# Phase network of FFN, attention mixing, gMLP and chunked RWKV layers

A Trainium2 kernel in Tile, and a series of changes to it. Each change is traced through the code, then its result is given.

The kernel keeps 256 tokens of width 1024 in SBUF as `n.x` and runs the phases of `STEPS` over them, with weights streamed by `Stream` as high and low F32R parts. The `Rwkv` phase cuts the tokens into four chunks of 64. Each `scan(c)` is a generator of three stages: the first forms `X`, the second fills half of `UV[c]`, and the third updates `ST` for c < 3 and writes 64 rows of `Y[t]`. TensorE does the products, ScalarE and VectorE empty PSUM, and `gate`, `post`, `post_T` and `outp` then turn each 128-token `Y[t]` into the output projection. Most large RWKV tiles share the 4 KiB slots of tag "s"; the framework adds the waits from each tile's reads and writes, and a slot passes on after its tile's last access.

## The kernel

This version passes the check below. Parts that the changes do not touch are left out, as marked.

~~~python
import math
from contextlib import ExitStack
import numpy as np
import concourse.bass as bass
import concourse.tile as tile
from concourse import mybir
from concourse.masks import make_identity
from concourse._compat import with_exitstack
F32 = mybir.dt.float32
F32R = mybir.dt.float32r
BF16 = mybir.dt.bfloat16
AF = mybir.ActivationFunctionType
ALU = mybir.AluOpType
AX = mybir.AxisListType
P = 128
D = 1024
S = 256
FF = 2816
L = 2
EPS = 1e-6
def _cols(a):
    a = np.asarray(a).reshape(-1)
    return a.reshape(-1, P).T
def _zero_half(a, half):
    out = np.zeros((P, 1), a.dtype)
    out[half * 64:half * 64 + 64, 0] = a
    return out
# ... lines 28 to 49 left out
_VSHAPES = {
# ... lines 51 to 55 left out
def _vec_offsets():
    off, n = {}, 0
    for name, a in _vec_parts({k: np.zeros(s, np.float32) for k, s in _VSHAPES.items()}):
        assert a.shape[0] == P, (name, a.shape)
        off[name] = n
        n += a.shape[1]
    return off, n
VO, NV = _vec_offsets()
# ... lines 64 to 82 left out
class Stream:
    def __init__(self, net, ahead):
        self.net, self.ahead, self.todo, self.done, self.place = net, ahead, [], 0, {}
        self.native, self.stop = set(), None
    def add(self, *srcs):
        self.todo.append(srcs)
        return len(self.todo) - 1
    def _load(self, i):
        n, nc = self.net, self.net.nc
        srcs = self.todo[i]
        raw = n.wp.tile([P, 2048], F32, tag="raw", name=f"raw{i}")
# ... lines 94 to 99 left out
        for h in range(2):
            pool, th, tl, bufs = self.place.get(i, (n.wp, "whi", "wlo", n.WB))
            hi = pool.tile([P, 1024], F32R, tag=th, name=f"whi{i}_{h}", bufs=bufs)
            lo = pool.tile([P, 1024], F32R, tag=tl, name=f"wlo{i}_{h}", bufs=bufs)
# ... lines 104 to 108 left out
    def get(self, i):
        self.load(i + self.ahead)
        return self.todo[i]
    def load(self, i):
        while self.done <= min(i, len(self.todo) - 1) and self.done != self.stop:
            self._load(self.done)
            self.done += 1
    def cols(self, i, c, n=512):
        hi, lo = self.get(i)[c // 2]
        o = (c % 2) * 512
        return hi[:, o:o + n], lo[:, o:o + n] if lo is not None else None
    def rows(self, i, c, half):
        hi, lo = self.get(i)[c]
        return hi[:, half * 512:half * 512 + 512], lo[:, half * 512:half * 512 + 512]
class Net:
    WB = 6
    def __init__(self, ctx, tc, A, out):
        self.tc, self.nc, self.A, self.out = tc, tc.nc, A, out
        nc = self.nc
        self.cp = ctx.enter_context(tc.tile_pool(name="cp", bufs=1))
        self.wp = ctx.enter_context(tc.tile_pool(name="wp", bufs=3))
        self.xp = ctx.enter_context(tc.tile_pool(name="xp", bufs=1))
        self.sp = ctx.enter_context(tc.tile_pool(name="sp", bufs=4))
        self.pp = ctx.enter_context(tc.tile_pool(name="pp", bufs=4, space=bass.MemoryType.PSUM))
        self.dp = ctx.enter_context(tc.tile_pool(name="dp", bufs=1, space=bass.MemoryType.DRAM))
        self.W = Stream(self, 2)
        self.x = self.cp.tile([P, 2, D], F32, name="x")
        self.V = self.cp.tile([P, NV], F32, name="V")
        nc.sync.dma_start(out=self.x, in_=A["x"].rearrange("b (t p) d -> p (b t) d", p=P))
        nc.sync.dma_start(out=self.V, in_=A["vec"])
        self.ident = self.cp.tile([P, P], F32, name="ident")
        make_identity(nc, self.ident)
        self.mhalf = self.cp.tile([P, 8], F32, name="mhalf")
        nc.vector.memset(self.mhalf, -0.5)
        self.ones = self.cp.tile([P, P], F32, name="ones")
        nc.vector.memset(self.ones, 1.0)
    def constants(self):
        lambdas(self)
    def v(self, name, k=0):
        o = VO[name] + k
        return self.V[:, o:o + 1]
    def ps(self, shape, name, dtype=F32):
        return self.pp.tile(shape, dtype, tag="ps", name=name)
    def acc(self, shape, name):
        return self.pp.tile(shape, F32, tag="acc", name=name)
    def mm3(self, ps, xh, xl, wh, wl, start, stop, **k):
        mm = self.nc.tensor.matmul
        mm(ps, xh, wh, start=start, stop=False, **k)
        mm(ps, xh, wl, start=False, stop=False, **k)
        mm(ps, xl, wh, start=False, stop=stop, **k)
    def mm3w(self, ps, xh, xl, wh, wl, start, stop, **k):
        mm = self.nc.tensor.matmul
        mm(ps, wh, xh, start=start, stop=False, **k)
        mm(ps, wh, xl, start=False, stop=False, **k)
        mm(ps, wl, xh, start=False, stop=stop, **k)
    def rsq(self, out, ss, n, eps, post=None):
        g = self.nc.gpsimd
        w = ss.shape[-1]
        ms = self.sp.tile([P, 8], F32, tag="ms", name="ms", bufs=8)[:, :w]
        g.tensor_scalar(ms, ss, 1.0 / n, eps, ALU.mult, ALU.add)
        if post is None:
            g.tensor_tensor(out, ms, self.mhalf[:, :w], ALU.pow)
        else:
            r = self.sp.tile([P, 8], F32, tag="ms", name="msr", bufs=8)[:, :w]
            g.tensor_tensor(r, ms, self.mhalf[:, :w], ALU.pow)
            g.tensor_scalar(out, r, post, None, ALU.mult)
    def rsq2(self, out, ss, n, eps):
        g = self.nc.gpsimd
        ms = self.sp.tile([P, 8], F32, tag="ms", name="ms", bufs=8)
        g.tensor_scalar(ms[:, 0:1], ss[0], 1.0 / n, eps, ALU.mult, ALU.add)
        g.tensor_scalar(ms[:, 1:2], ss[1], 1.0 / n, ms[:, 0:1], ALU.mult, ALU.add)
        g.tensor_tensor(out, ms[:, 1:2], self.mhalf[:, 0:1], ALU.pow)
    def small(self, w, name):
        return self.sp.tile([P, w], F32, tag=f"sm{w}", name=name, bufs=12)
    def sumsq(self, src, name):
        junk = self.sp.tile([P, D], BF16, tag="junk", name="junk", bufs=1)
# ... lines 185 to 193 left out
    def xpose(self, t, gain):
        nc = self.nc
        if t == 0:
            self.XH = self.xp.tile([P, 8, S], F32R, tag="xh", name="xh")
            self.XL = self.xp.tile([P, 8, S], F32R, tag="xl", name="xl")
# ... lines 199 to 215 left out
    def xstats(self, t, rs):
        self.rsq(rs[:, t:t + 1], self.sumsq(self.x[:, t, :], f"ss{t}"), D, EPS)
    def split(self, hi, lo, src):
        self.nc.scalar.activation(hi, src, AF.Copy)
        self.nc.vector.tensor_sub(lo, src, hi.bitcast(F32))
    def bcast(self, src, n, tag, pool=None, bufs=None):
        t = (pool or self.xp).tile([P, n], F32, tag=tag, name=tag, bufs=bufs)
        self.nc.sync.dma_start(out=t, in_=src.partition_broadcast(P))
        return t
def colblock(src, r0, c0, w=512):
    return [(lambda raw: raw.rearrange("p (c n) -> p c n", c=4)[:, :, :w],
             src[r0:r0 + 512, c0:c0 + w].rearrange("(c p) n -> p c n", p=P))]
def rowblock(src, r0):
    return [(lambda raw: raw.rearrange("p (c n) -> p c n", c=2),
             src[r0:r0 + 256, :].rearrange("(c p) n -> p c n", p=P))]
class Phase:
    def __init__(self, net):
        self.net = net
        self.plan()
    def start(self, t):
        n = self.net
        if t == 0:
            self.rs = n.sp.tile([P, 2], F32, tag="rs", name="rs", bufs=3)
        n.xpose(t, self.gain)
        n.xstats(t, self.rs)
class FFN(Phase):
    def __init__(self, net, gate, up, down, gain, post=None, rms=None):
        self.gate, self.up, self.down, self.gain, self.post, self.rms = gate, up, down, gain, post, rms
        super().__init__(net)
    def plan(self):
        W = self.net.W
        self.bg, self.bu, self.bd = {}, {}, {}
        def dn(j):
            nb = 2 if j < 5 else 1
            self.bd[j] = [W.add(*rowblock(self.down, j * 512 + b * 256)) for b in range(nb)]
# ... lines 251 to 275 left out
    def run(self, mid):
        n = self.net
        nc, tc, W = n.nc, n.tc, n.W
        with tc.tile_pool(name="ffn", bufs=2) as fp:
# ... lines 280 to 287 left out
            def silu(j, t, ps):
                with tc.high_priority():
                    sg[t] = fp.tile([P, 512], F32, tag="sg", name=f"sg{j}_{t}")
                    nc.scalar.activation(sg[t], ps, AF.Silu, scale=self.rs[:, t:t + 1])
            def hmul(j, t, ps):
                with tc.high_priority():
                    w = ps.shape[-1]
                    hh[j, t] = fp.tile([P, 512], F32, tag="hh", name=f"hh{j}_{t}")
                    nc.vector.scalar_tensor_tensor(
                        hh[j, t][:, :w], ps, self.rs[:, t:t + 1], sg[t][:, :w], ALU.mult, ALU.mult)
            def trans(j, t):
                w = 4 if j < 5 else 2
                if t == 0:
                    gT[j] = [fp.tile([P, 4, S], F32R, tag=f"gT{s}", name=f"gT{s}_{j}") for s in "hl"]
# ... lines 302 to 318 left out
            for j in range(5):
                def gate(t):
                    ps = n.ps([P, 512], f"g{j}_{t}")
                    self.proj(ps, self.bg[j], t)
                    silu(j, t, ps)
                def up(t):
                    ps = n.ps([P, 512], f"u{j}_{t}")
                    self.proj(ps, self.bu[j], t)
                    hmul(j, t, ps)
# ... lines 328 to 346 left out
            for t in range(2):
                self.proj(gu[t], self.bg[5], t)
                with tc.high_priority():
                    sg[t] = fp.tile([P, 512], F32, tag="sg", name=f"sg5_{t}")
# ... lines 351 to 364 left out
            self.finish(1, gB)
    def finish(self, t, gB):
        n = self.net
        nc, tc = n.nc, n.tc
# ... lines 369 to 381 left out
class MixA(Phase):
    def __init__(self, net, l):
        self.l, self.gain = l, f"mix_norm{l}"
        self.w_in, self.w_out = net.A["w_in"][l], net.A["w_out"][l]
        super().__init__(net)
    def plan(self):
        W = self.net.W
        def cols(c0):
            return [W.add(*colblock(self.w_in, b * 512, c0)) for b in range(2)]
# ... lines 391 to 398 left out
    def run(self, mid):
# ... lines 400 to 402 left out
        with tc.tile_pool(name="mixA", bufs=1) as mp:
            YH = mp.tile([P, 8, S], F32R, name="YH")
            YL = mp.tile([P, 8, S], F32R, name="YL")
            qT = [mp.tile([P, 4, S], F32, name=f"qT{c}") for c in range(2)]
            kT = mp.tile([P, 4, S], F32, name="kT")
            vt = mp.tile([P, 2, 512], F32, name="vt")
            zp = mp.tile([P, 2, S + 30], F32, name="zp")
            up = mp.tile([P, 2, S + 16], F32, name="up")
            wg = mp.tile([P, 2, P], F32, name="wg")
            al = n.wp.tile([P, 2048], F32, tag="raw", name="al")
            nc.sync.dma_start(out=al, in_=n.A["c_alibi"].rearrange("p a b c -> p (a b c)"))
            alibi = mp.tile([P, 4, 2, S], BF16, name="alibi")
            nc.vector.tensor_copy(alibi.rearrange("p a b c -> p (a b c)"), al)
            identb = mp.tile([P, P], BF16, name="identb")
            nc.vector.tensor_copy(identb, n.ident)
            cpool = mp.tile([P, 2, S], F32, name="cpool")
            nc.sync.dma_start(out=cpool, in_=n.A["c_pool"])
            c256 = mp.tile([P, P], F32, name="c256")
# ... lines 421 to 427 left out
            def work(name):
                return mp.tile([P, 2, S + 16], F32, tag="work", name=name, bufs=6)
# ... lines 430 to 475 left out
            dg = mp.tile([P, 2, P], F32, name="dg")
# ... lines 477 to 480 left out
            rB = mp.tile([P, S], F32, name="rB")
            nc.scalar.activation(rB.rearrange("p (a b) -> p a b", a=2), rp, AF.Copy)
            rB2 = rB.unsqueeze(1).to_broadcast([P, 2, S])
            gs = mp.tile([P, 2, S], F32, name="gs")
# ... lines 485 to 488 left out
            zc = mp.tile([P, 2, S], F32, name="zc")
# ... lines 490 to 501 left out
            def conv(m):
                for _ in range(m):
                    next(taps, None)
# ... lines 505 to 517 left out
            def pool_in(m):
                for c in range(8):
                    hi, lo = W.get(self.bp)[c // 4]
                    o = (c % 4) * 256 + m * P
                    n.mm3w(pl[:, m, :], n.XH[:, c, :], n.XL[:, c, :], hi[:, o:o + P], lo[:, o:o + P],
                           c == 0, c == 7)
            dd = mp.tile([P, 2, S], F32, name="dd")
            def pool_win():
                U = up[:, :, 8:8 + S]
                nc.vector.tensor_tensor(U, pl, rB2, ALU.mult)
                N = S + 16
# ... lines 529 to 544 left out
            def s_a(t, h):
# ... lines 546 to 549 left out
                with tc.high_priority():
# ... lines 551 to 561 left out
                    a = mp.tile([P, S], F32, tag="aa", name="aa", bufs=2)
# ... lines 563 to 565 left out
            def s_b(t, h):
# ... lines 567 to 570 left out
                aT = mp.tile([P, 2, P], F32, tag="aT", name="aT", bufs=2)
# ... lines 572 to 574 left out
            def s_c(t, h):
# ... lines 576 to 579 left out
                with tc.high_priority():
# ... lines 581 to 583 left out
                    on = mp.tile([P, P], F32, tag="on", name="on", bufs=2)
# ... lines 585 to 595 left out
            ac = {}
            def outp(t, ks):
                if t not in ac:
                    ac[t] = [n.acc([P, 512], f"y{t}{h}") for h in range(2)]
                ts = slice(t * P, t * P + P)
                for k in ks:
                    for half in range(2):
                        wh, wl = W.rows(self.bo[k // 2], k % 2, half)
                        n.mm3(ac[t][half], YH[:, k, ts], YL[:, k, ts], wh, wl, k == 2, k == 1)
# ... lines 605 to 665 left out
    def update(self, t, ps):
        n = self.net
        with n.tc.high_priority():
            for h in range(2):
                xs = n.x[:, t, h * 512:h * 512 + 512]
                n.nc.vector.tensor_add(xs, xs, ps[h])
def lambdas(n):
    nc, A = n.nc, n.A
    lv = n.wp.tile([P, 2048], F32, tag="raw", name="lv")[:, :4 * L * 64].rearrange("p (a b c) -> p a b c", a=4, b=L)
# ... lines 675 to 677 left out
    sm = n.cp.tile([P, 2, L], F32, name="lsum")
    nc.vector.tensor_reduce(out=sm, in_=lv[:, 0:2], axis=AX.X, op=ALU.add)
    nc.scalar.activation(sm, sm, AF.Exp)
    lm = n.cp.tile([P, L], F32, name="lam")
# ... lines 682 to 685 left out
def rms_resid(n, t, ps, gB):
    nc = n.nc
    with n.tc.high_priority():
        tmps, ss = [], []
        for h in range(2):
            ss.append(n.sumsq(ps[h], f"fs{h}"))
            tmp = n.sp.tile([P, 512], F32, tag="rtmp", name="rtmp", bufs=2)
            nc.vector.tensor_tensor(tmp, ps[h], gB[:, h * 512:h * 512 + 512], ALU.mult)
            tmps.append(tmp)
        r = n.small(1, "frs")
        n.rsq2(r, ss, D, EPS)
        for h in range(2):
            xs = n.x[:, t, h * 512:h * 512 + 512]
            nc.vector.scalar_tensor_tensor(xs, tmps[h], r, xs, ALU.mult, ALU.add)
class Gmlp(Phase):
    def __init__(self, net, gain, rms):
        self.gain, self.rms = gain, rms
        self.w_in, self.w_out = net.A["a_w_in_2"][0], net.A["a_w_out_2"][0]
        super().__init__(net)
    def plan(self):
        W = self.net.W
# ... lines 707 to 714 left out
    def run(self, mid):
# ... lines 716 to 718 left out
        with tc.tile_pool(name="gmlp", bufs=2) as fp:
            wsT = fp.tile([P, 8, P], F32, name="wsT", bufs=1)
# ... lines 721 to 723 left out
            vv = fp.tile([P, 2, 2048], F32, name="vv", bufs=1)
            bst = fp.tile([P, 2, 4, 6], F32, name="bst", bufs=1)
            def gelu(out, ps, t, bB):
                with tc.high_priority():
                    nc.vector.scalar_tensor_tensor(out, ps, rs[:, t:t + 1], bB, ALU.mult, ALU.add)
                    nc.scalar.activation(out, out, AF.Gelu_apprx_tanh)
# ... lines 730 to 760 left out
            def trans(j, t):
                if t == 0:
                    gT[j] = [fp.tile([P, 4, S], F32R, tag=f"gT{s}", name=f"gT{s}_{j}") for s in "hl"]
# ... lines 764 to 779 left out
            for j in range(4):
                bB = n.bcast(A["a_b_in_2"][0, j * 512:j * 512 + 512], 512, "bB", pool=fp)
                up = [n.ps([P, 512], f"u{j}_{t}") for t in range(2)]
                for t in range(2):
                    self.proj(up[t], self.bu[j], t)
                    uu[j, t] = fp.tile([P, 512], F32, tag="uu", name=f"uu{j}_{t}", bufs=4)
# ... lines 786 to 802 left out
class Ple(Phase):
    def __init__(self, net, i):
        self.i, self.gain, self.rms = i, f"ng{i}_6", net.A["norm_g_2"][i, 7]
        self.wg, self.wp = net.A["ple_w_gate_2"][i], net.A["ple_w_proj_2"][i]
        super().__init__(net)
    def plan(self):
        W = self.net.W
        self.bp = W.add(*rowblock(self.wp, 0))
        self.bg = [[W.add(*colblock(self.wg, b * 512, c * 512)) for b in range(2)] for c in range(2)]
    proj = FFN.proj
    def start(self, t):
        n = self.net
        if t == 0:
            self.pH, self.pL = (n.xp.tile([P, 2, S], F32R, tag=f"p{s}", name=f"p{s}") for s in "HL")
            pT = n.sp.tile([P, 2, S], F32, tag="rtmp", name="pT", bufs=2)
# ... lines 818 to 832 left out
    def run(self, mid):
        n = self.net
        nc, tc = n.nc, n.tc
        with tc.tile_pool(name="ple", bufs=2) as fp:
            gB = n.bcast(self.rms, D, "gB", bufs=1)
            sig = [fp.tile([P, D], F32, tag="sig", name=f"sig{t}") for t in range(2)]
            for c in range(2):
                for t in range(2):
# ... lines 841 to 848 left out
                    if c:
                        rms_resid(n, t, [sig[t][:, 0:512], sig[t][:, 512:1024]], gB)
            mid()
class Rwkv(Phase):
    SLOTS = 19
    C = math.exp(-0.5)
    def __init__(self, net, gain, rms):
        self.gain, self.rms = gain, rms
        self.w_in, self.w_out = net.A["b_w_in_2"][0], net.A["b_w_out_2"][0]
        super().__init__(net)
    def plan(self):
        W = self.net.W
        def blk(i, b, c):
            return W.add(*colblock(self.w_in[i], b * 512, c * 512))
# ... lines 863 to 865 left out
        W.native |= {b for h in self.bv for b in h}
        self.bo = [W.add(*rowblock(self.w_out, b * 256)) for b in range(4)]
    def start(self, t):
        n = self.net
        nc = n.nc
        if t == 0:
            self.rs = n.sp.tile([P, 2], F32, tag="rs", name="rs", bufs=3)
        n.xstats(t, self.rs)
        if t == 0:
            self.hT = n.xp.tile([P, 8, S], F32, tag="xh", name="hT")
            self.dx = n.xp.tile([P, 8, S], F32, tag="xl", name="dx")
        hT, dx = self.hT, self.dx
        ts = slice(t * P, t * P + P)
        with n.tc.high_priority():
            dg = n.sp.tile([P, P], F32, tag="dg", name="dg", bufs=1)
# ... lines 881 to 886 left out
            for h in range(2):
                for c in range(4):
                    k = h * 4 + c
                    if h == t:
                        nc.scalar.activation(hT[:, k, ts], pts[h][:, c, :], AF.Copy, scale=n.v(self.gain, k))
                    else:
                        nc.vector.tensor_scalar(hT[:, k, ts], pts[h][:, c, :], n.v(self.gain, k), None, ALU.mult)
            for h in range(2):
                ks = slice(h * 4, h * 4 + 4)
                if t == 0:
                    nc.vector.tensor_scalar(dx[:, ks, 0:1], hT[:, ks, 0:1], -1.0, None, ALU.mult)
                    nc.vector.tensor_tensor(dx[:, ks, 1:P], hT[:, ks, :P - 1], hT[:, ks, 1:P], ALU.subtract)
                else:
                    nc.vector.tensor_tensor(dx[:, ks, P:], hT[:, ks, P - 1:S - 1], hT[:, ks, P:], ALU.subtract)
    def run(self, mid):
        with self.net.tc.tile_pool(name="rwkv", bufs=self.SLOTS) as mp:
            self._run(mid, mp)
    def _run(self, mid, mp):
        n = self.net
# ... lines 906 to 908 left out
        def slot(shape, name, dtype=F32):
            return mp.tile([P] + shape, dtype, tag="s", name=name)
        def ring(shape, name, tag="whi"):
            return n.wp.tile([P] + shape, F32, tag=tag, name=name, bufs=n.WB)
        def tmp(shape, name, tag="t"):
            return mp.tile([P] + shape, F32, tag=tag, name=name, bufs=4 if tag == "t" else 2)
        def one(shape, name, dtype=F32, p=P):
            return mp.tile([p] + shape, dtype, name=name, bufs=1)
        dma = nc.sync.dma_start
        tt_ = nc.vector.tensor_tensor
        stt = nc.vector.scalar_tensor_tensor
        act = nc.scalar.activation
        gmask = one([2, P], "gmask")
        dma(out=gmask, in_=A["c_gmask"])
# ... lines 923 to 938 left out
        E = one([4, P], "E", BF16, 24)
# ... lines 940 to 947 left out
        hT, dx = self.hT, self.dx
        def mix(i, k, out):
            stt(out, dx[:, k, :], n.v("mu", i * 8 + k), hT[:, k, :], ALU.mult, ALU.add)
        def split_slots(name):
            parts = [[slot([4, S], f"{name}{s}{h}", F32R) for s in "hl"] for h in range(2)]
            return lambda k: [a[:, k % 4, :] for a in parts[k // 4]]
        def mix_split(i, k, X):
            m = tmp([S], "mixed")
            mix(i, k, m)
            n.split(*X(k), m)
        def steps(blocks, banks, X):
            for bi, b in enumerate(blocks):
                for c in range(4):
                    k = bi * 4 + c
                    hi, lo = W.get(b)[c // 2]
                    xh, xl = X(k)
                    for m in range(4):
                        o = (c % 2) * 512 + m * P
                        n.mm3w(banks[m // 2][:, m % 2, :], xh, xl, hi[:, o:o + P], lo[:, o:o + P],
                               k == 0 and m % 2 == 0, k == 7, skip_group_check=True)
                    yield
# ... lines 969 to 973 left out
        def k_sq(h, banks):
            for b in range(2):
                for m in range(2):
                    k = h * 4 + b * 2 + m
                    sq = tmp([S], "kksq", "q")
                    with tc.high_priority():
                        act(sq, banks[b][:, m, :], AF.Square, scale=n.v("k_k", k))
                    for t in range(2):
                        mm(ssp[:, t, 2 * k:2 * k + 2], sq[:, t * P:t * P + P], heads2, start=True, stop=True)
                    if m == 1:
                        act(kr[h][:, b * 2:b * 2 + 2, :], banks[b], AF.Copy)
                    yield
        def k_rn(h):
            with tc.high_priority():
                r = n.sp.tile([P, 2, 8], F32, tag="gn", name="rn", bufs=6)
                nc.vector.tensor_scalar(r, ssp[:, :, h * 8:h * 8 + 8], 1e-24, None, ALU.max)
                rf = r.rearrange("p a b -> p (a b)")
                nc.gpsimd.tensor_tensor(rf, rf, mh, ALU.pow)
                b16 = one([2, 3, 8], f"b16{h}", BF16)
                for j in range(3):
                    nc.vector.tensor_copy(b16[:, :, j, :], r)
                    if j < 2:
                        tt_(r, r, b16[:, :, j, :], ALU.subtract)
            return b16
        def k_kk(h, b16):
# ... lines 999 to 1054 left out
        def decay(h):
            for c in range(4):
                nc.vector.tensor_tensor_scan(sg[h][:, c, :], reset, sg[h][:, c, :], 0.0, ALU.mult, ALU.add)
            p = Pt[h] = slot([4, S], f"P{h}")
            act(p, sg[h], AF.Exp, scale=-self.C)
            act(sg[h], sg[h], AF.Exp, scale=self.C)
            nc.gpsimd.tensor_copy(Pc.rearrange("p c k -> p k c")[:, h * 4:h * 4 + 4, :], p[:, :, 63::64])
        AR = {}
        BK = {}
        hi_ = lambda c: 1 - c % 2
        lo_ = lambda c: c % 2
        def pair(a, t):
            return a[:, :, t * P:t * P + P].rearrange("p k (c s) -> p k c s", s=64)
        def ab(h):
            for t in range(2):
                AR[t, h] = slot([4, 4, 64], f"AR{t}{h}")
                act(AR[t, h][:, :, 1:3, 0:1], pair(kkn[h], t)[:, :, :, 0:1], AF.Copy, scale=-1.0)
                for c in range(2):
                    stt(AR[t, h][:, :, 1 + c, 1:], pair(kkn[h], t)[:, :, c, 1:], -1.0, pair(Pt[h], t)[:, :, c, :63],
                        ALU.mult, ALU.mult)
            tt_(kkn[h], kkn[h], aa[h], ALU.mult)
            for t in range(2):
                BK[t, h] = slot([4, 4, 64], f"BK{t}{h}")
                tt_(BK[t, h][:, :, 1:3, :], pair(kkn[h], t), pair(Pi[h], t), ALU.mult)
        def k_new(h):
            for c in range(4):
                k = h * 4 + c
                act(aa[h][:, c, :], aa[h][:, c, :], AF.Identity, scale=n.v("k_a", k), bias=nka[:, k:k + 1])
            stt(kr[h], aa[h], 1.0, kr[h], ALU.add, ALU.mult)
            for t in range(2):
                tt_(BK[t, h][:, :, 0::3, :], pair(kr[h], t), pair(Pi[h], t), ALU.mult)
        def stack(a, c, k):
            return a[c // 2, k // 4][:, k % 4, (c % 2) * 2:(c % 2) * 2 + 2, :].rearrange("p a b -> p (a b)")
        bon = {}
        def r_out(h, banks):
            if h == 0:
                bon[0] = n.ps([P, 2, 16], "bon")
            for b in range(2):
                ks = slice(b * 2, b * 2 + 2)
                for t in range(2):
                    tt_(AR[t, h][:, ks, 0::3, :], pair(banks[b], t), pair(Pt[h][:, ks], t), ALU.mult)
                for m in range(2):
                    c = b * 2 + m
                    k = h * 4 + c
                    q = tmp([S], "rkq", "q")
                    stt(q, banks[b][:, m, :], n.v("r_k", k), kr[h][:, c, :], ALU.mult, ALU.mult)
                    for t in range(2):
                        mm(bon[0][:, t, 2 * k:2 * k + 2], q[:, t * P:t * P + P], heads2, start=True, stop=True)
                    yield
        W.stop = self.bo[0]
        def acc2(name):
            return [n.acc([P, 2, S], name) for _ in range(2)]
# ... lines 1107 to 1111 left out
        for i, _ in enumerate(steps(self.bk[0], kb, Xk)):
            if i > 2:
                next(wa, None)
                next(wa, None)
        sq = k_sq(0, kb)
        kb = acc2("kps")
        zz = z(0)
        for i, _ in enumerate(steps(self.bk[1], kb, Xk)):
            next(wa, None)
            next(wa, None)
            next(sq, None)
            if i == 3:
                b16 = k_rn(0)
# ... lines 1125 to 1130 left out
        rb = acc2("rps")
        sq = k_sq(1, kb)
        zz = z(1)
        gg = lora_g()
        Xv = [slot([4, S], f"v{h}") for h in range(2)]
        for i, _ in enumerate(steps(self.br[0], rb, Xr)):
            next(kk, None)
            next(zz, None)
            next(sq, None)
            if i == 1:
                decay(0)
                ab(0)
            next(gg, None)
            mix(2, i, Xv[i // 4][:, i % 4, :])
            if i == 3:
                b16 = k_rn(1)
            if i == 6:
                kk = k_kk(1, b16)
                next(kk, None)
        for _ in kk:
            pass
        for _ in gg:
            pass
        decay(1)
        ab(1)
        k_new(0)
        ro = r_out(0, rb)
        rb = acc2("rps")
        for i, _ in enumerate(steps(self.br[1], rb, Xr)):
            if i > 1:
                next(ro, None)
        for _ in ro:
            pass
        k_new(1)
        ro = r_out(1, rb)
        next(ro)
        next(ro)
        xa = n.xp.tile([P, 2, 32, 32], F32, tag="xh", name="xa")
        xb = n.xp.tile([P, 2, 32, 32], F32, tag="xl", name="xb")
# ... lines 1170 to 1172 left out
        for t in range(2):
            bank = [(n.ps if t else n.acc)([P, 8, 64], f"n{t}{p}") for p in range(2)]
            next(ro, None)
            for k in range(8):
                for c in (2 * t, 2 * t + 1):
                    o = hi_(c) * 64
                    for p in range(2):
                        hs = slice(p * 64, p * 64 + 64)
                        mm(bank[p][o:o + 64, k, :], BK[t, k // 4][hs, k % 4, 1 + c % 2, :],
                           AR[t, k // 4][hs, k % 4, 1 + c % 2, :], start=True, stop=True)
            with tc.high_priority():
                for p in range(2):
# ... lines 1185 to 1204 left out
        V = {}
        UV = {}
# ... lines 1207 to 1218 left out
        def v_stack(t):
            for c in (2 * t, 2 * t + 1):
                UV[c] = (ring if c < 2 else slot)([16, 64], f"UV{c}")
                rs = slice(lo_(c) * 64, lo_(c) * 64 + 64)
                act(UV[c][rs], V[t][rs], AF.Copy)
        def bonus(t):
            tt_(V[t], V[t], bons[:, t].unsqueeze(2).to_broadcast([P, 16, 64]), ALU.mult)
        G = {}
        def make_G(c):
            G[c] = [(ring if c < 2 else slot)([8, P], f"G{c}{p}") for p in range(2)]
            for q in range(2):
                bank = [n.ps([P, 4, P], f"g{c}{q}{p}") for p in range(2)]
                for i in range(4):
                    for p in range(2):
                        k = q * 4 + i
                        hs = slice(p * 64, p * 64 + 64)
                        mm(bank[p][:, i, :], stack(BK, c, k)[hs], stack(AR, c, k)[hs], start=True, stop=True)
                with tc.high_priority():
                  for p in range(2):
                    tt_(G[c][p][:, q * 4:q * 4 + 4, :], bank[p],
                        gmask[:, c % 2, :].unsqueeze(1).to_broadcast([P, 4, P]), ALU.mult)
        BKt = {}
        def make_BKt(c):
            BKt[c] = ring([8, P], f"BKt{c}", "wlo") if c < 2 else slot([8, P], f"BKt{c}")
            for q in range(2):
                pt = n.ps([P, 4, P], f"bkt{c}{q}")
                for i in range(4):
                    nc.tensor.transpose(pt[:, i, :], stack(BK, c, q * 4 + i), n.ident)
                copy = nc.vector.tensor_copy if c < 2 else nc.scalar.copy
                copy(BKt[c][:, q * 4:q * 4 + 4, :], pt)
        Z = {}
        def make_Z(c):
            t = c // 2
            o = hi_(c) * 64
            b1, b2 = slice(o, o + 32), slice(o + 32, o + 64)
            lane = lambda k, p: t * 16 + p * 8 + k
            with tc.high_priority():
                for b, cs, copy in ((b1, slice(0, 32), nc.scalar.copy), (b2, slice(32, 64), nc.vector.tensor_copy)):
                    copy(Z[t][b].rearrange("s (k p) t -> s p k t", p=2)[:, :, :, cs],
                         T1[b, :, t * 16:t * 16 + 16].rearrange("s t (p k) -> s p k t", p=2))
                qp = n.ps([P, 16, 32], f"zq{c}")
                for k in range(8):
                    for p in range(2):
                        mm(qp[b2, 2 * k + p, :], G[c][p][b1, k, o + 32:o + 64], T2[b1, :, lane(k, p)], start=True, stop=True)
                Q = n.sp.tile([P, 16, 32], F32, tag="rtmp", name=f"Q{c}", bufs=2)
                (nc.vector.tensor_copy if c < 2 else nc.scalar.copy)(Q[b2], qp[b2])
            yield
            with tc.high_priority():
                zp = n.ps([P, 16, 32], f"zo{c}")
                for k in range(8):
                    for p in range(2):
                        mm(zp[b1, 2 * k + p, :], Q[b2, 2 * k + p, :], T1[b2, :, lane(k, p)], start=True, stop=True)
                act(Z[t][b1, :, 32:64], zp[b1], AF.Copy)
            yield
        def scan(c):
            t, par = c // 2, c % 2
            a0, r0 = hi_(c) * 64, lo_(c) * 64
            ah, rh = slice(a0, a0 + 64), slice(r0, r0 + 64)
            xy = [n.acc([P, 8, 64], f"xy{c}{q}") for q in range(2)]
            if par == 0:
                Y[t] = slot([16, 64], f"Y{t}")
            for q in range(2):
# ... lines 1281 to 1285 left out
                for h in range(8):
                    k, p = q * 4 + h // 2, h % 2
                    mm(xy[q][ah, h, :], G[c][p][rh, k, ah], UV[c][rh, q * 8 + h, :], start=(c == 0 and h == 0), stop=True,
                       skip_group_check=True)
                with tc.high_priority():
                    act(X[ah, q * 8:q * 8 + 8, :], xy[q][ah], AF.Copy)
            yield
            for q in range(2):
                up = n.ps([P, 8, 64], f"u{c}{q}")
                for h in range(8):
                    mm(up[ah, h, :], Z[t][ah, q * 8 + h, :], X[ah, q * 8 + h, :], start=True, stop=True)
                with tc.high_priority():
                    act(UV[c][ah, q * 8:q * 8 + 8, :], up[ah], AF.Copy)
            yield
            for q in range(2):
                if c < 3:
                    sp = n.ps([P, 4, P], f"st{c}{q}")
                    for i in range(4):
                        k = q * 4 + i
                        mm(sp[:, i, :], BKt[c][:, k, :], UV[c][:, 2 * k:2 * k + 2, :].rearrange("p a b -> p (a b)"),
                           start=True, stop=True)
                    with tc.high_priority():
                        for p in range(2):
                            hs = slice(p * 64, p * 64 + 64)
                            sv = ST[hs, q * 4:q * 4 + 4, p * 64:p * 64 + 64]
                            if c:
                                tt_(sv, sp[hs, :, p * 64:p * 64 + 64], sv, ALU.add)
                            tt_(sv, sv if c else sp[hs, :, p * 64:p * 64 + 64],
                                Pc[hs, c, q * 4:q * 4 + 4].unsqueeze(2).to_broadcast([64, 4, 64]), ALU.mult)
                for h in range(8):
                    k, p = q * 4 + h // 2, h % 2
                    mm(xy[q][rh, h, :], G[c][p][:, k, rh], UV[c][:, q * 8 + h, :], start=(c == 0 and h == 0), stop=True,
                       skip_group_check=True)
                act(Y[t][rh, q * 8:q * 8 + 8, :], xy[q][rh], AF.Copy)
            yield
        gT = one([2, 2, P], "gT")
        late = {}
        def gate_load():
            late["ly"] = [n.bcast(A["b_lnx_2"][0, j], D, "s", pool=mp, bufs=self.SLOTS) for j in range(2)]
            g2 = late["g2"] = [slot([D], f"g2_{i}") for i in range(2)]
            dma(out=g2[0], in_=A["b_g2_2"][0, 0:128])
            dma(out=g2[1][0:32], in_=A["b_g2_2"][0, 128:160])
        def gate_T(t):
            gp = n.ps([P, 2, P], f"gT{t}")
            nc.tensor.transpose(gp[:, 0, :], gs[:, t, 0:128], n.ident)
            nc.tensor.transpose(gp[0:32, 1, :], gs[:, t, 128:160], n.ident)
            act(gT[:, t, 0, :], gp[:, 0, :], AF.Copy)
            act(gT[0:32, t, 1, :], gp[0:32, 1, :], AF.Copy)
        gl, c1 = {}, {}
        def gate(t):
            ly, g2 = late["ly"], late["g2"]
            gl[t] = slot([D], f"gl{t}")
            c1[t] = V[t].rearrange("p a b -> p (a b)")
            tt_(c1[t], c1[t], ly[1], ALU.add)
            for half in range(2):
                hs = slice(half * 512, half * 512 + 512)
                ps = n.ps([P, 512], f"g{t}{half}")
                mm(ps, gT[:, t, 0, :], g2[0][:, hs], start=True, stop=False)
                mm(ps, gT[0:32, t, 1, :], g2[1][0:32, hs], start=False, stop=True)
                tt_(gl[t][:, hs], ps, ly[0][:, hs], ALU.mult)
                tt_(c1[t][:, hs], ps, c1[t][:, hs], ALU.mult)
        def post(t):
            hs = [slice(q * 512, q * 512 + 512) for q in range(2)]
            y = [Y[t][:, q * 8:q * 8 + 8, :] for q in range(2)]
            yf = [Y[t].rearrange("p a b -> p (a b)")[:, h] for h in hs]
            gn = lambda nm: n.sp.tile([P, 8], F32, tag="gn", name=nm, bufs=6)
            sq, r = [], []
            with tc.high_priority():
                for q in range(2):
                    sm = gn("gsum")
                    nc.vector.tensor_reduce(out=sm, in_=y[q], axis=AX.X, op=ALU.add)
                    nc.vector.tensor_scalar(sm, sm, 1.0 / 64, None, ALU.mult)
                    tt_(y[q], y[q], sm.unsqueeze(2).to_broadcast([P, 8, 64]), ALU.subtract)
                    sq.append(n.sp.tile([P, 8, 64], F32, tag="rtmp", name=f"ysq{t}{q}", bufs=2))
                    act(sq[q], y[q], AF.Square)
                for q in range(2):
                    vr = gn("gvar")
                    nc.vector.tensor_reduce(out=vr, in_=sq[q], axis=AX.X, op=ALU.add)
                    r.append(gn("gr"))
                    n.rsq(r[q], vr, 64, 64e-5)
                    tt_(yf[q], yf[q], gl[t][:, hs[q]], ALU.mult)
                for q in range(2):
                    tt_(y[q], y[q], r[q].unsqueeze(2).to_broadcast([P, 8, 64]), ALU.mult)
                    tt_(yf[q], yf[q], c1[t][:, hs[q]], ALU.add)
        yh, yl = {}, {}
        def post_T(t):
            yf = Y[t].rearrange("p a b -> p (a b)")
            yh[t], yl[t] = (slot([8, P], f"y{s}{t}", F32R) for s in "hl")
            with tc.high_priority():
                for q in range(2):
                    pt = n.ps([P, 4, P], f"yT{t}{q}")
                    for i in range(4):
                        nc.tensor.transpose(pt[:, i, :], yf[:, (q * 4 + i) * P:(q * 4 + i) * P + P], n.ident)
                    qs = slice(q * 4, q * 4 + 4)
                    n.split(yh[t][:, qs, :], yl[t][:, qs, :], pt)
        ac = {}
        def outp(t, ks=range(8)):
            if t not in ac:
                ac[t] = [n.acc([P, 512], f"y{t}{h}") for h in range(2)]
            for k in ks:
                for half in range(2):
                    wh, wl = W.rows(self.bo[k // 2], k % 2, half)
                    n.mm3(ac[t][half], yh[t][:, k, :], yl[t][:, k, :], wh, wl, k == 0, k == 7)
        W.place = {self.bo[3]: (mp, "s", "s", self.SLOTS)}
        vp = v_proj(0)
        for _ in vp:
            next(ro, None)
        bons = one([2, 16], "bons")
        act(bons, bon[0], AF.Copy)
        vp = v_proj(1)
        for _ in vp:
            pass
        make_G(0)
        make_BKt(0)
        v_stack(0)
        xz = n.xp.tile([P, 8, S], F32, tag="xh", name="xz").rearrange("p a b -> p (a b)")
        xs = n.xp.tile([P, 8, S], F32, tag="xl", name="xs").rearrange("p a b -> p (a b)")
        for t in range(2):
            Z[t] = xz[:, t * D:t * D + D].rearrange("p (h s) -> p h s", s=64)
        X = xs[:, 0:D].rearrange("p (h i) -> p h i", i=64)
        ST = xs[:, D:2 * D].rearrange("p (k i) -> p k i", i=P)
# ... lines 1407 to 1409 left out
        Y = [None, None]
        zz = [make_Z(c) for c in range(4)]
        sc = [scan(c) for c in range(4)]
        next(zz[0])
        make_G(1)
# ... lines 1415 to 1417 left out
        W.stop = None
        next(sc[0])
        next(zz[1])
        next(sc[0])
        next(sc[0])
        make_G(2)
        v_stack(1)
        next(sc[1])
        next(zz[2])
        next(sc[1])
        next(zz[2])
        next(sc[1])
        make_G(3)
        W.load(self.bo[1])
        make_BKt(2)
        gate_T(0)
        gate_T(1)
        gate_load()
        next(sc[2])
        next(zz[3])
        next(sc[2])
        next(zz[3])
        bonus(0)
        gate(0)
        next(sc[2])
        post(0)
        W.load(self.bo[3])
        bonus(1)
        gate(1)
        next(sc[3])
        next(sc[3])
        next(sc[3])
        post(1)
        post_T(0)
        outp(0, range(6))
        post_T(1)
        outp(0, range(6, 8))
        rms_resid(n, 0, ac[0], gB)
        outp(1, range(6))
        mid()
        outp(1, range(6, 8))
        rms_resid(n, 1, ac[1], gB)
STEPS = [(k, l) for l in range(L) for k in ("ffn1", "mixA", "ffn2")] + [
    (k, i) for i in range(L) for k in ("f1", "mix", "f2", "ple")]
@with_exitstack
def tile_net(ctx: ExitStack, tc: tile.TileContext, A, out, steps=STEPS):
    nc = tc.nc
    n = Net(ctx, tc, A, out)
    def phase(kind, i):
        if kind in ("ffn1", "ffn2"):
            return FFN(n, A[f"{kind}_w_gate"][i], A[f"{kind}_w_up"][i], A[f"{kind}_w_down"][i], f"{kind}_norm{i}",
                       post=A["post_norm"][i] if kind == "ffn2" else None)
        if kind == "mixA":
            return MixA(n, i)
        if kind in ("f1", "f2"):
            j = int(kind[1]) - 1
            w = A["ffn_w13_2"][i, j]
            return FFN(n, w[:, :FF], w[:, FF:], A["ffn_w2_2"][i, j], f"ng{i}_{4 * j}", rms=A["norm_g_2"][i, 4 * j + 1])
        if kind == "mix":
            return Gmlp(n, "ng0_2", A["norm_g_2"][0, 3]) if i == 0 else Rwkv(n, "ng1_2", A["norm_g_2"][1, 3])
        return Ple(n, i)
# ... lines 1479 to 1488 left out
_INS = ["x", "ffn1_w_gate", "ffn1_w_up", "ffn1_w_down", "w_in", "pool_w", "lambda_q1", "lambda_k1", "lambda_q2",
# ... lines 1490 to 1492 left out
_OUTS = [((1, S, D), "float32")]
# ... lines 1494 to 1500 left out
def kernel(**inputs):
# ... lines 1502 to 1507 left out
    for name, a in _arrays(inputs).items():
        arrays[f"in_{name}_dram"] = a
        args[name] = nc.dram_tensor(f"in_{name}_dram", a.shape, _mybir.dt.from_np(a.dtype), kind="ExternalInput").ap()
    shape, dtype = _OUTS[0]
    out = nc.dram_tensor("out_0_dram", shape, _mybir.dt.from_np(np.dtype(dtype)), kind="ExternalOutput").ap()
# ... lines 1513 to 1517 left out
~~~

## The check

Each version is built for the chip and then run in the instruction-level simulator with its race detector on. The run must end, and the outputs must be finite and agree with the reference within bounds. A version can fail by a data race (a PSUM bank conflict among them), a semaphore race, a deadlock, NaN or inf, wrong values, a read of memory that it has not written, or a refusal by the build. The simulator fills memory that was never written with NaN and refuses most reads of bytes that still belong to an earlier tile. Tile gives a tile its slot at its first write; tiles of one tag take their slots in the order in which the code first writes them, while other ready work may be reordered; a deadlock over slots is found when the kernel is built.

## Change 1, to the kernel above

This one passes the check and is taken as given; a later change starts from it.

~~~diff
--- before.py
+++ after.py
@@ -850,7 +850,7 @@
                         rms_resid(n, t, [sig[t][:, 0:512], sig[t][:, 512:1024]], gB)
             mid()
 class Rwkv(Phase):
-    SLOTS = 19
+    SLOTS = 20
     C = math.exp(-0.5)
     def __init__(self, net, gain, rms):
         self.gain, self.rms = gain, rms
@@ -910,8 +910,8 @@
             return mp.tile([P] + shape, dtype, tag="s", name=name)
         def ring(shape, name, tag="whi"):
             return n.wp.tile([P] + shape, F32, tag=tag, name=name, bufs=n.WB)
-        def tmp(shape, name, tag="t"):
-            return mp.tile([P] + shape, F32, tag=tag, name=name, bufs=4 if tag == "t" else 2)
+        def tmp(shape, name):
+            return mp.tile([P] + shape, F32, tag="t", name=name, bufs=3)
         def one(shape, name, dtype=F32, p=P):
             return mp.tile([p] + shape, dtype, name=name, bufs=1)
         dma = nc.sync.dma_start
@@ -975,7 +975,7 @@
             for b in range(2):
                 for m in range(2):
                     k = h * 4 + b * 2 + m
-                    sq = tmp([S], "kksq", "q")
+                    sq = tmp([S], "kksq")
                     with tc.high_priority():
                         act(sq, banks[b][:, m, :], AF.Square, scale=n.v("k_k", k))
                     for t in range(2):
@@ -1096,7 +1096,7 @@
                 for m in range(2):
                     c = b * 2 + m
                     k = h * 4 + c
-                    q = tmp([S], "rkq", "q")
+                    q = tmp([S], "rkq")
                     stt(q, banks[b][:, m, :], n.v("r_k", k), kr[h][:, c, :], ALU.mult, ALU.mult)
                     for t in range(2):
                         mm(bon[0][:, t, 2 * k:2 * k + 2], q[:, t * P:t * P + P], heads2, start=True, stop=True)
@@ -1141,7 +1141,6 @@
                 decay(0)
                 ab(0)
             next(gg, None)
-            mix(2, i, Xv[i // 4][:, i % 4, :])
             if i == 3:
                 b16 = k_rn(1)
             if i == 6:
@@ -1149,16 +1148,18 @@
                 next(kk, None)
         for _ in kk:
             pass
-        for _ in gg:
-            pass
         decay(1)
         ab(1)
         k_new(0)
         ro = r_out(0, rb)
         rb = acc2("rps")
         for i, _ in enumerate(steps(self.br[1], rb, Xr)):
+            next(gg, None)
+            mix(2, i, Xv[i // 4][:, i % 4, :])
             if i > 1:
                 next(ro, None)
+        for _ in gg:
+            pass
         for _ in ro:
             pass
         k_new(1)
@@ -1244,8 +1245,7 @@
                 pt = n.ps([P, 4, P], f"bkt{c}{q}")
                 for i in range(4):
                     nc.tensor.transpose(pt[:, i, :], stack(BK, c, q * 4 + i), n.ident)
-                copy = nc.vector.tensor_copy if c < 2 else nc.scalar.copy
-                copy(BKt[c][:, q * 4:q * 4 + 4, :], pt)
+                act(BKt[c][:, q * 4:q * 4 + 4, :], pt, AF.Copy)
         Z = {}
         def make_Z(c):
             t = c // 2
@@ -1253,15 +1253,15 @@
             b1, b2 = slice(o, o + 32), slice(o + 32, o + 64)
             lane = lambda k, p: t * 16 + p * 8 + k
             with tc.high_priority():
-                for b, cs, copy in ((b1, slice(0, 32), nc.scalar.copy), (b2, slice(32, 64), nc.vector.tensor_copy)):
-                    copy(Z[t][b].rearrange("s (k p) t -> s p k t", p=2)[:, :, :, cs],
-                         T1[b, :, t * 16:t * 16 + 16].rearrange("s t (p k) -> s p k t", p=2))
+                for b, cs in ((b1, slice(0, 32)), (b2, slice(32, 64))):
+                    act(Z[t][b].rearrange("s (k p) t -> s p k t", p=2)[:, :, :, cs],
+                        T1[b, :, t * 16:t * 16 + 16].rearrange("s t (p k) -> s p k t", p=2), AF.Copy)
                 qp = n.ps([P, 16, 32], f"zq{c}")
                 for k in range(8):
                     for p in range(2):
                         mm(qp[b2, 2 * k + p, :], G[c][p][b1, k, o + 32:o + 64], T2[b1, :, lane(k, p)], start=True, stop=True)
                 Q = n.sp.tile([P, 16, 32], F32, tag="rtmp", name=f"Q{c}", bufs=2)
-                (nc.vector.tensor_copy if c < 2 else nc.scalar.copy)(Q[b2], qp[b2])
+                act(Q[b2], qp[b2], AF.Copy)
             yield
             with tc.high_priority():
                 zp = n.ps([P, 16, 32], f"zo{c}")
@@ -1398,6 +1398,8 @@
         make_G(0)
         make_BKt(0)
         v_stack(0)
+        gate_T(0)
+        gate_T(1)
         xz = n.xp.tile([P, 8, S], F32, tag="xh", name="xz").rearrange("p a b -> p (a b)")
         xs = n.xp.tile([P, 8, S], F32, tag="xl", name="xs").rearrange("p a b -> p (a b)")
         for t in range(2):
@@ -1430,29 +1432,25 @@
         make_G(3)
         W.load(self.bo[1])
         make_BKt(2)
-        gate_T(0)
-        gate_T(1)
         gate_load()
+        bonus(0)
+        bonus(1)
+        gate(0)
+        post(0)
         next(sc[2])
         next(zz[3])
         next(sc[2])
         next(zz[3])
-        bonus(0)
-        gate(0)
         next(sc[2])
-        post(0)
-        W.load(self.bo[3])
-        bonus(1)
         gate(1)
+        post_T(0)
         next(sc[3])
         next(sc[3])
         next(sc[3])
         post(1)
-        post_T(0)
-        outp(0, range(6))
+        outp(0)
+        rms_resid(n, 0, ac[0], gB)
         post_T(1)
-        outp(0, range(6, 8))
-        rms_resid(n, 0, ac[0], gB)
         outp(1, range(6))
         mid()
         outp(1, range(6, 8))
~~~

## Change 2, on top of change 1

~~~diff
--- before.py
+++ after.py
@@ -1295,7 +1295,10 @@
                 for h in range(8):
                     mm(up[ah, h, :], Z[t][ah, q * 8 + h, :], X[ah, q * 8 + h, :], start=True, stop=True)
                 with tc.high_priority():
-                    act(UV[c][ah, q * 8:q * 8 + 8, :], up[ah], AF.Copy)
+                    if q == 0:
+                        act(UV[c][ah, 0:8, :], up[ah], AF.Copy)
+                    else:
+                        nc.vector.tensor_copy(UV[c][ah, 8:16, :], up[ah])
             yield
             for q in range(2):
                 if c < 3:
@@ -1345,28 +1348,24 @@
                 tt_(gl[t][:, hs], ps, ly[0][:, hs], ALU.mult)
                 tt_(c1[t][:, hs], ps, c1[t][:, hs], ALU.mult)
         def post(t):
-            hs = [slice(q * 512, q * 512 + 512) for q in range(2)]
-            y = [Y[t][:, q * 8:q * 8 + 8, :] for q in range(2)]
-            yf = [Y[t].rearrange("p a b -> p (a b)")[:, h] for h in hs]
-            gn = lambda nm: n.sp.tile([P, 8], F32, tag="gn", name=nm, bufs=6)
-            sq, r = [], []
             with tc.high_priority():
                 for q in range(2):
-                    sm = gn("gsum")
-                    nc.vector.tensor_reduce(out=sm, in_=y[q], axis=AX.X, op=ALU.add)
+                    hs = slice(q * 512, q * 512 + 512)
+                    y = Y[t][:, q * 8:q * 8 + 8, :]
+                    yf = Y[t].rearrange("p a b -> p (a b)")[:, hs]
+                    sm = n.sp.tile([P, 8], F32, tag="gn", name="gsum", bufs=6)
+                    nc.vector.tensor_reduce(out=sm, in_=y, axis=AX.X, op=ALU.add)
                     nc.vector.tensor_scalar(sm, sm, 1.0 / 64, None, ALU.mult)
-                    tt_(y[q], y[q], sm.unsqueeze(2).to_broadcast([P, 8, 64]), ALU.subtract)
-                    sq.append(n.sp.tile([P, 8, 64], F32, tag="rtmp", name=f"ysq{t}{q}", bufs=2))
-                    act(sq[q], y[q], AF.Square)
-                for q in range(2):
-                    vr = gn("gvar")
-                    nc.vector.tensor_reduce(out=vr, in_=sq[q], axis=AX.X, op=ALU.add)
-                    r.append(gn("gr"))
-                    n.rsq(r[q], vr, 64, 64e-5)
-                    tt_(yf[q], yf[q], gl[t][:, hs[q]], ALU.mult)
-                for q in range(2):
-                    tt_(y[q], y[q], r[q].unsqueeze(2).to_broadcast([P, 8, 64]), ALU.mult)
-                    tt_(yf[q], yf[q], c1[t][:, hs[q]], ALU.add)
+                    tt_(y, y, sm.unsqueeze(2).to_broadcast([P, 8, 64]), ALU.subtract)
+                    sq = n.sp.tile([P, 8, 64], F32, tag="rtmp", name=f"ysq{t}{q}", bufs=2)
+                    act(sq, y, AF.Square)
+                    vr = n.sp.tile([P, 8], F32, tag="gn", name="gvar", bufs=6)
+                    nc.vector.tensor_reduce(out=vr, in_=sq, axis=AX.X, op=ALU.add)
+                    r = n.sp.tile([P, 8], F32, tag="gn", name="gr", bufs=6)
+                    n.rsq(r, vr, 64, 64e-5)
+                    tt_(yf, yf, gl[t][:, hs], ALU.mult)
+                    tt_(y, y, r.unsqueeze(2).to_broadcast([P, 8, 64]), ALU.mult)
+                    tt_(yf, yf, c1[t][:, hs], ALU.add)
         yh, yl = {}, {}
         def post_T(t):
             yf = Y[t].rearrange("p a b -> p (a b)")
~~~

The change has VectorE copy the second half of UV[c] out of PSUM in scan, and rewrites post so that each half of Y[t] is finished before the other begins. Two things are to be checked: whether both halves of UV[c] are complete before scan's third-stage matmuls read them, and whether the "gn" and "rtmp" tiles in post stay live until their last reader under the new order.

`up` is a new `n.ps` tile for each q. ScalarE writes `UV[c][ah, 0:8, :]` for q = 0 and VectorE `UV[c][ah, 8:16, :]` for q = 1, the ranges that `q * 8:q * 8 + 8` gave. Each `up` holds 8 × 64 float32 values, 2 KiB, a whole bank. The Trainium skill, page "PSUM — Partial Sum Buffer", places collisions in one bank and quadrant, and two live `up` tiles share no bank. The third stage reads `UV[c][:, 2 * k:2 * k + 2, :]` and `UV[c][:, q * 8 + h, :]`; its matmuls depend on both writers through the tile, so both halves are complete.

In `post`, a half takes three "gn" tiles, six per call against `bufs=6`. `sm` ends at the subtraction, `vr` at `n.rsq`, `r` at `tt_(y, y, r...)`, all before the other half begins. `sq` is read once, by the second reduction, and "rtmp" has two buffers. `y` and `yf` name the same 512 elements, and the multiply by `gl[t]` follows the `Square` that reads them, so each half gets the same operations in the same order.

Verdict: it passes the check.

Result: the version passed the check.

## Change 3, on top of change 2

~~~diff
--- before.py
+++ after.py
@@ -1397,8 +1397,6 @@
         make_G(0)
         make_BKt(0)
         v_stack(0)
-        gate_T(0)
-        gate_T(1)
         xz = n.xp.tile([P, 8, S], F32, tag="xh", name="xz").rearrange("p a b -> p (a b)")
         xs = n.xp.tile([P, 8, S], F32, tag="xl", name="xs").rearrange("p a b -> p (a b)")
         for t in range(2):
@@ -1431,11 +1429,9 @@
         make_G(3)
         W.load(self.bo[1])
         make_BKt(2)
+        gate_T(0)
+        gate_T(1)
         gate_load()
-        bonus(0)
-        bonus(1)
-        gate(0)
-        post(0)
         next(sc[2])
         next(zz[3])
         next(sc[2])
~~~

The change moves gate_T(0) and gate_T(1) from after v_stack(0) to just before gate_load, and takes out the calls bonus(0), bonus(1), gate(0) and post(0) that followed gate_load. Two things are to be checked: whether Y[0] is normalised, gated and joined with c1[0] when post_T(0) splits it, and whether V[1] is scaled by bons when gate(1) forms c1[1].

`gate(t)` reads `late["ly"]`, which `gate_load` fills, and `post(t)` reads `gl[t]`, which `gate(t)` makes, so neither can run for t = 0 ahead of `gate_load()`. From there to `post_T(0)` the calls are now three `next(sc[2])`, two `next(zz[3])` and `gate(1)`. `Y[0]` holds what scan(0) wrote in rows 0:64 and scan(1) in rows 64:128. It is written memory, but the mean removal, the variance scaling, the product with `gl[0]` and the addition of `c1[0]` are all inside `post(0)`. `post_T(0)` transposes and splits the raw scan output, and `outp(0)` projects it into tokens 0 to 127. Those rows come out wrong.

`bonus(1)` is where `V[1]` is multiplied by `bons[:, 1]`, and its call ahead of `gate(1)` is deleted. `gate(1)` therefore forms `c1[1]` as the unscaled `V[1]` plus `ly[1]`, times the gate, and `post(1)` adds that to `Y[1]`. This second fault spoils tokens 128 to 255. Moving `gate_T` does no harm, since both calls still precede `gate(1)`.

Verdict: it gives wrong values.

Result: the version gave wrong values.

~~~text
output 0 (1, 256, 1024): relative error 4.979e-01 (under 2e-2 is asked for); farthest at (0, 71, 627): 5.292231559753418 for -1.9421881437301636
~~~

## Change 4, on top of change 2

~~~diff
--- before.py
+++ after.py
@@ -1245,7 +1245,8 @@
                 pt = n.ps([P, 4, P], f"bkt{c}{q}")
                 for i in range(4):
                     nc.tensor.transpose(pt[:, i, :], stack(BK, c, q * 4 + i), n.ident)
-                act(BKt[c][:, q * 4:q * 4 + 4, :], pt, AF.Copy)
+                copy = nc.vector.tensor_copy if c < 2 else nc.scalar.copy
+                copy(BKt[c][:, q * 4:q * 4 + 4, :], pt)
         Z = {}
         def make_Z(c):
             t = c // 2
@@ -1253,15 +1254,15 @@
             b1, b2 = slice(o, o + 32), slice(o + 32, o + 64)
             lane = lambda k, p: t * 16 + p * 8 + k
             with tc.high_priority():
-                for b, cs in ((b1, slice(0, 32)), (b2, slice(32, 64))):
-                    act(Z[t][b].rearrange("s (k p) t -> s p k t", p=2)[:, :, :, cs],
-                        T1[b, :, t * 16:t * 16 + 16].rearrange("s t (p k) -> s p k t", p=2), AF.Copy)
+                for b, cs, copy in ((b1, slice(0, 32), nc.scalar.copy), (b2, slice(32, 64), nc.vector.tensor_copy)):
+                    copy(Z[t][b].rearrange("s (k p) t -> s p k t", p=2)[:, :, :, cs],
+                         T1[b, :, t * 16:t * 16 + 16].rearrange("s t (p k) -> s p k t", p=2))
                 qp = n.ps([P, 16, 32], f"zq{c}")
                 for k in range(8):
                     for p in range(2):
                         mm(qp[b2, 2 * k + p, :], G[c][p][b1, k, o + 32:o + 64], T2[b1, :, lane(k, p)], start=True, stop=True)
                 Q = n.sp.tile([P, 16, 32], F32, tag="rtmp", name=f"Q{c}", bufs=2)
-                act(Q[b2], qp[b2], AF.Copy)
+                (nc.vector.tensor_copy if c < 2 else nc.scalar.copy)(Q[b2], qp[b2])
             yield
             with tc.high_priority():
                 zp = n.ps([P, 16, 32], f"zo{c}")
@@ -1295,10 +1296,7 @@
                 for h in range(8):
                     mm(up[ah, h, :], Z[t][ah, q * 8 + h, :], X[ah, q * 8 + h, :], start=True, stop=True)
                 with tc.high_priority():
-                    if q == 0:
-                        act(UV[c][ah, 0:8, :], up[ah], AF.Copy)
-                    else:
-                        nc.vector.tensor_copy(UV[c][ah, 8:16, :], up[ah])
+                    act(UV[c][ah, q * 8:q * 8 + 8, :], up[ah], AF.Copy)
             yield
             for q in range(2):
                 if c < 3:
@@ -1397,8 +1395,6 @@
         make_G(0)
         make_BKt(0)
         v_stack(0)
-        gate_T(0)
-        gate_T(1)
         xz = n.xp.tile([P, 8, S], F32, tag="xh", name="xz").rearrange("p a b -> p (a b)")
         xs = n.xp.tile([P, 8, S], F32, tag="xl", name="xs").rearrange("p a b -> p (a b)")
         for t in range(2):
@@ -1427,26 +1423,27 @@
         next(zz[2])
         next(sc[1])
         next(zz[2])
-        next(sc[1])
         make_G(3)
         W.load(self.bo[1])
         make_BKt(2)
+        gate_T(0)
+        gate_T(1)
         gate_load()
-        bonus(0)
-        bonus(1)
-        gate(0)
-        post(0)
         next(sc[2])
         next(zz[3])
         next(sc[2])
         next(zz[3])
+        bonus(0)
+        gate(0)
         next(sc[2])
+        post(0)
+        bonus(1)
         gate(1)
-        post_T(0)
         next(sc[3])
         next(sc[3])
         next(sc[3])
         post(1)
+        post_T(0)
         outp(0)
         rms_resid(n, 0, ac[0], gB)
         post_T(1)
~~~

The change splits the BKt, Z and Q copies between ScalarE and VectorE, puts all UV copies on ScalarE, removes one next(sc[1]), and moves the gate_T, bonus, gate, post and post_T calls later. Two things are to be checked: whether every stage of scan(1) has updated ST and Y[0] before scan(2) and post(0) use them, and whether "s" slots free up for gl, yh/yl and bo[3] in first-write order.

`scan` yields after each of its three stages, and `act(Y[t][rh, q * 8:q * 8 + 8, :], xy[q][rh], AF.Copy)` stands in the third. With one call gone, `next(sc[1])` is called twice: the first forms `X`, the second fills `UV[1]`, and the third stage never runs. For c = 1, `r0 = lo_(c) * 64` is 64, so the skipped line is the one that writes rows 64:128 of `Y[0]`. The third `next(sc[0])` wrote rows 0:64 and gave the tile its slot. `post(0)` then starts with `tensor_reduce` over `Y[t][:, q * 8:q * 8 + 8, :]`, all 128 partitions. Rows 64 to 127 still hold the bytes of the slot's earlier tile, and that read is refused. A chip would normalise those stale bytes.

The skipped stage also holds chunk 1's update of `ST`, so scan(2) works on a state without it. That is a second fault, but it reads written memory and only bends values.

The slots suffice: `UV`, `G`, `BKt[2]`, `Y[0]`, `ly`, `g2` and `gl[0]` make 13, with `Y[1]`, `V` and `AR[1, h]` 18 of 20.

Verdict: it reads memory that it has not written, or goes out of bounds.

Result: the version read memory that it had not written, or went out of bounds.

~~~text
RuntimeError: Attempt to read data for sbuf tensor Y0_14894 (id: 2434) accessed memory that's potentially conflicting with
  - sg1_13691 (line 910, id: 2293)
~~~

## Change 5, on top of change 2

~~~diff
--- before.py
+++ after.py
@@ -850,7 +850,7 @@
                         rms_resid(n, t, [sig[t][:, 0:512], sig[t][:, 512:1024]], gB)
             mid()
 class Rwkv(Phase):
-    SLOTS = 20
+    SLOTS = 19
     C = math.exp(-0.5)
     def __init__(self, net, gain, rms):
         self.gain, self.rms = gain, rms
@@ -910,8 +910,8 @@
             return mp.tile([P] + shape, dtype, tag="s", name=name)
         def ring(shape, name, tag="whi"):
             return n.wp.tile([P] + shape, F32, tag=tag, name=name, bufs=n.WB)
-        def tmp(shape, name):
-            return mp.tile([P] + shape, F32, tag="t", name=name, bufs=3)
+        def tmp(shape, name, tag="t"):
+            return mp.tile([P] + shape, F32, tag=tag, name=name, bufs=4 if tag == "t" else 2)
         def one(shape, name, dtype=F32, p=P):
             return mp.tile([p] + shape, dtype, name=name, bufs=1)
         dma = nc.sync.dma_start
@@ -1141,6 +1141,7 @@
                 decay(0)
                 ab(0)
             next(gg, None)
+            mix(2, i, Xv[i // 4][:, i % 4, :])
             if i == 3:
                 b16 = k_rn(1)
             if i == 6:
@@ -1148,18 +1149,16 @@
                 next(kk, None)
         for _ in kk:
             pass
+        for _ in gg:
+            pass
         decay(1)
         ab(1)
         k_new(0)
         ro = r_out(0, rb)
         rb = acc2("rps")
         for i, _ in enumerate(steps(self.br[1], rb, Xr)):
-            next(gg, None)
-            mix(2, i, Xv[i // 4][:, i % 4, :])
             if i > 1:
                 next(ro, None)
-        for _ in gg:
-            pass
         for _ in ro:
             pass
         k_new(1)
@@ -1245,7 +1244,8 @@
                 pt = n.ps([P, 4, P], f"bkt{c}{q}")
                 for i in range(4):
                     nc.tensor.transpose(pt[:, i, :], stack(BK, c, q * 4 + i), n.ident)
-                act(BKt[c][:, q * 4:q * 4 + 4, :], pt, AF.Copy)
+                copy = nc.vector.tensor_copy if c < 2 else nc.scalar.copy
+                copy(BKt[c][:, q * 4:q * 4 + 4, :], pt)
         Z = {}
         def make_Z(c):
             t = c // 2
@@ -1253,15 +1253,15 @@
             b1, b2 = slice(o, o + 32), slice(o + 32, o + 64)
             lane = lambda k, p: t * 16 + p * 8 + k
             with tc.high_priority():
-                for b, cs in ((b1, slice(0, 32)), (b2, slice(32, 64))):
-                    act(Z[t][b].rearrange("s (k p) t -> s p k t", p=2)[:, :, :, cs],
-                        T1[b, :, t * 16:t * 16 + 16].rearrange("s t (p k) -> s p k t", p=2), AF.Copy)
+                for b, cs, copy in ((b1, slice(0, 32), nc.scalar.copy), (b2, slice(32, 64), nc.vector.tensor_copy)):
+                    copy(Z[t][b].rearrange("s (k p) t -> s p k t", p=2)[:, :, :, cs],
+                         T1[b, :, t * 16:t * 16 + 16].rearrange("s t (p k) -> s p k t", p=2))
                 qp = n.ps([P, 16, 32], f"zq{c}")
                 for k in range(8):
                     for p in range(2):
                         mm(qp[b2, 2 * k + p, :], G[c][p][b1, k, o + 32:o + 64], T2[b1, :, lane(k, p)], start=True, stop=True)
                 Q = n.sp.tile([P, 16, 32], F32, tag="rtmp", name=f"Q{c}", bufs=2)
-                act(Q[b2], qp[b2], AF.Copy)
+                (nc.vector.tensor_copy if c < 2 else nc.scalar.copy)(Q[b2], qp[b2])
             yield
             with tc.high_priority():
                 zp = n.ps([P, 16, 32], f"zo{c}")
@@ -1295,10 +1295,7 @@
                 for h in range(8):
                     mm(up[ah, h, :], Z[t][ah, q * 8 + h, :], X[ah, q * 8 + h, :], start=True, stop=True)
                 with tc.high_priority():
-                    if q == 0:
-                        act(UV[c][ah, 0:8, :], up[ah], AF.Copy)
-                    else:
-                        nc.vector.tensor_copy(UV[c][ah, 8:16, :], up[ah])
+                    act(UV[c][ah, q * 8:q * 8 + 8, :], up[ah], AF.Copy)
             yield
             for q in range(2):
                 if c < 3:
@@ -1397,8 +1394,6 @@
         make_G(0)
         make_BKt(0)
         v_stack(0)
-        gate_T(0)
-        gate_T(1)
         xz = n.xp.tile([P, 8, S], F32, tag="xh", name="xz").rearrange("p a b -> p (a b)")
         xs = n.xp.tile([P, 8, S], F32, tag="xl", name="xs").rearrange("p a b -> p (a b)")
         for t in range(2):
@@ -1431,25 +1426,29 @@
         make_G(3)
         W.load(self.bo[1])
         make_BKt(2)
+        gate_T(0)
+        gate_T(1)
         gate_load()
-        bonus(0)
-        bonus(1)
-        gate(0)
-        post(0)
         next(sc[2])
         next(zz[3])
         next(sc[2])
         next(zz[3])
+        bonus(0)
+        gate(0)
         next(sc[2])
+        post(0)
+        W.load(self.bo[3])
+        bonus(1)
         gate(1)
-        post_T(0)
         next(sc[3])
         next(sc[3])
         next(sc[3])
         post(1)
-        outp(0)
+        post_T(0)
+        outp(0, range(6))
+        post_T(1)
+        outp(0, range(6, 8))
         rms_resid(n, 0, ac[0], gB)
-        post_T(1)
         outp(1, range(6))
         mid()
         outp(1, range(6, 8))
~~~

The change sets SLOTS to 19, gives tmp a tag argument with four "t" buffers, moves the lora_g and Xv work earlier, reassigns copy engines, and reorders the closing calls around W.load(self.bo[3]). Two things are to be checked: whether 19 "s" slots serve Xv, Y, gl, bo[3] and yh/yl in first-write order, and whether the "t" buffers serve mixed, kksq and rkq without a circular wait.

`mix(2, i, Xv[i // 4][:, i % 4, :])` is in the `br[0]` loop, writing `Xv[0]` from i = 0 and `Xv[1]` from i = 4, with `decay(0)` and `ab(0)` at i = 1. That is line for line the order the printed kernel runs in 19 slots. At `gate_load()`, `UV[2]`, `UV[3]`, four tiles of `G`, `BKt[2]` and `Y[0]` make 8; `ly` and `g2` make 12, `gl[0]` 13, `Y[1]` 14, and with `V` and `AR[1, h]` counted, 18. At `W.load(self.bo[3])`, scan(2) and `post(0)` are over: 12 remain, `bo[3]` makes 16 and `gl[1]` 17. `post_T(0)` meets `Y[0]`, `Y[1]` and `bo[3]`, 6 plus its own 2; `post_T(1)` reaches 9. The 19 slots serve every first write.

`tmp([S], "kksq")` and `tmp([S], "rkq")` pass no tag, so they share the four "t" buffers with `mixed`. In `mix_split`, `mixed` is read by `n.split` in the same call, in `lora_wa` and `lora_g` by matmuls before the next yield, and `kksq` and `rkq` by two matmuls each before the next yield. None of these readers stands behind a later "t" write, so no wait closes on itself.

Verdict: it passes the check.

Result: the version passed the check.

## Change 6, on top of change 2

~~~diff
--- before.py
+++ after.py
@@ -1440,16 +1440,22 @@
         next(zz[3])
         next(sc[2])
         next(zz[3])
+        bonus(0)
+        gate(0)
         next(sc[2])
+        post(0)
+        W.load(self.bo[3])
+        bonus(1)
         gate(1)
-        post_T(0)
         next(sc[3])
         next(sc[3])
         next(sc[3])
         post(1)
-        outp(0)
+        post_T(0)
+        outp(0, range(6))
+        post_T(1)
+        outp(0, range(6, 8))
         rms_resid(n, 0, ac[0], gB)
-        post_T(1)
         outp(1, range(6))
         mid()
         outp(1, range(6, 8))
~~~

The change inserts bonus(0), gate(0), post(0), W.load(self.bo[3]) and bonus(1) around the last next(sc[2]), moves post_T(0) after post(1), and splits outp(0) around post_T(1). Two things are to be checked: whether V[0], V[1] and Y[0] each receive their in-place bonus and post updates exactly once, and whether the "s" slots free up for gl, bo[3] and yh/yl in first-write order.

`bonus(0)`, `bonus(1)`, `gate(0)` and `post(0)` already stand after `gate_load()`, and the diff keeps them while adding the same four calls around the last `next(sc[2])`. All update `V` or `Y[0]` in place. The first `gate(0)` makes `c1[0]` a view of `V[0]` and leaves (V·bons + `ly[1]`) times the gate there. The second `bonus(0)` multiplies that by `bons[:, 0]` again, and the second `gate(0)` adds `ly[1]` and applies the gate once more. The second `post(0)` takes the finished `Y[0]`, subtracts its group means, rescales it, multiplies by `gl[0]` and adds the twice-gated `c1[0]`. `post_T(0)` comes after both, so tokens 0 to 127 are wrong. `V[1]` is multiplied by `bons[:, 1]` twice ahead of `gate(1)`, which spoils tokens 128 to 255 too.

The first `gl[0]` has its last reader in the first `post(0)`, so the second takes a free slot: 13 with `UV`, `G`, `BKt[2]`, `Y[0]`, `ly` and `g2`, or 18 of 20 with `Y[1]`, `V` and `AR[1, h]`. At `W.load(self.bo[3])` the count is 16. The slots hold; the values do not.

Verdict: it gives wrong values.

Result: the version gave wrong values.

~~~text
output 0 (1, 256, 1024): relative error 4.538e-01 (under 2e-2 is asked for); farthest at (0, 35, 703): -4.127598285675049 for 3.4707653522491455
~~~
